# A change to a kernel

A Trainium2 kernel in raw Bass. Each change is traced through the code before it is run; then its result is given, and at the end why.

## The inputs

From the reference program:

~~~python
D_MODEL = 2048
BATCH = 1
SEQ = 128
DEPTH = 1
DEC_BATCH = 1
DEC_SEQ = 256
PAST_LEN = 128
GRID_W = 64
HEAD_DIM = 128
D_MIX = D_MODEL
D_ATTN = D_MIX // 2
D_CONV = D_MIX - D_ATTN
N_HEADS = D_ATTN // HEAD_DIM
N_KV_HEADS = 2
GQA_GROUP = N_HEADS // N_KV_HEADS
D_KV = N_KV_HEADS * HEAD_DIM
CONV_WIDTH = 3
N_EXPERTS = 16
EC_CAPACITY_FACTOR = 2
D_FF_EXPERT = D_MODEL // 2
Q_BLOCK = 128
ROPE_THETA = 10000.0
RMS_EPS = 1e-6
D_IN_PROJ = D_ATTN + 2 * D_KV + 3 * D_CONV
N_MOD = 6
kernel_name = "hybrid_attn_shortconv_ec_moe_dit_step"
_drawn_inputs = setup_inputs
def setup_inputs(seed: int = 0) -> dict:
    key = jax.random.key(seed)
    ks = jax.random.split(key, 24)
    f32 = jnp.float32
    nrm = lambda k, shape, s: jax.random.normal(k, shape, f32) * s
    d_in_s = D_MODEL ** -0.5
    return {
        "x_prompt": nrm(ks[0], (BATCH, SEQ, D_MODEL), 1.0),
        "x_sample": nrm(ks[1], (DEC_BATCH, DEC_SEQ, D_MODEL), 1.0),
        "cache_k": nrm(ks[2], (DEC_BATCH, DEPTH, PAST_LEN, N_KV_HEADS, HEAD_DIM), 1.0),
        "cache_v": nrm(ks[3], (DEC_BATCH, DEPTH, PAST_LEN, N_KV_HEADS, HEAD_DIM), 1.0),
        "c": nrm(ks[4], (DEC_BATCH, D_MODEL), 1.0),
        "c_ctx": nrm(ks[5], (D_MODEL,), 1.0),
        "w_ada": nrm(ks[6], (DEPTH, D_MODEL, N_MOD * D_MODEL), 0.5 * d_in_s),
        "b_ada": nrm(ks[7], (DEPTH, N_MOD * D_MODEL), 0.02),
        "g_norm1": 1.0 + nrm(ks[8], (DEPTH, D_MODEL), 0.02),
        "w_in": nrm(ks[9], (DEPTH, D_MODEL, D_IN_PROJ), d_in_s),
        "g_q": 1.0 + nrm(ks[10], (DEPTH, HEAD_DIM), 0.02),
        "g_k": 1.0 + nrm(ks[11], (DEPTH, HEAD_DIM), 0.02),
        "conv_w": nrm(ks[12], (DEPTH, CONV_WIDTH, D_CONV), CONV_WIDTH ** -0.5),
        "g_attn_out": 1.0 + nrm(ks[13], (DEPTH, D_ATTN), 0.02),
        "g_conv_out": 1.0 + nrm(ks[14], (DEPTH, D_CONV), 0.02),
        "w_out": nrm(ks[15], (DEPTH, D_MIX, D_MODEL), D_MIX ** -0.5),
        "g_norm2": 1.0 + nrm(ks[16], (DEPTH, D_MODEL), 0.02),
        "w_router": nrm(ks[17], (DEPTH, D_MODEL, N_EXPERTS), d_in_s),
        "w_gate": nrm(ks[18], (DEPTH, N_EXPERTS, D_MODEL, D_FF_EXPERT), d_in_s),
        "w_up": nrm(ks[19], (DEPTH, N_EXPERTS, D_MODEL, D_FF_EXPERT), d_in_s),
        "w_down": nrm(ks[20], (DEPTH, N_EXPERTS, D_FF_EXPERT, D_MODEL), D_FF_EXPERT ** -0.5),
    }
def setup_inputs(seed=0):
    import zlib
    import numpy as np
    out = dict(_drawn_inputs(seed))
    spreads = {}
    factors = {'g_norm1': 2.997, 'g_q': 8.0, 'g_attn_out': 8.0, 'g_conv_out': 8.0, 'g_norm2': 8.0}
    for name, (base, spread) in spreads.items():
        noise = np.random.default_rng([zlib.crc32(name.encode()), seed]).standard_normal(out[name].shape)
        drawn = base * np.exp(spread * noise) if base else spread * noise
        out[name] = __import__('jax').numpy.asarray(drawn.astype(out[name].dtype))
    for name, factor in factors.items():
        out[name] = (out[name] * factor).astype(out[name].dtype)
    return out
~~~

## The kernel

This version passes the check below. Parts that the changes do not touch are left out, as marked.

~~~python
from contextlib import ExitStack
import numpy as np
import concourse.bass as bass
from concourse import mybir
F32 = mybir.dt.float32
F32R = mybir.dt.float32r
ALU = mybir.AluOpType
ACT = mybir.ActivationFunctionType
AX_X = mybir.AxisListType.X
P = 128
D = 2048
KC = D // P
T_CTX, T_LAT = 128, 256
T = T_CTX + T_LAT
NT = T // P
HD = 128
NH, NKV = 8, 2
GROUP = NH // NKV
D_ATTN = NH * HD
D_CONV = D - D_ATTN
AC = D_ATTN // P
CCH = D_CONV // P
D_KV = NKV * HD
N_MOD = 6
NE = 16
FF = D // 2
# ... lines 27 to 37 left out
BLK = 512
UC = 256
UNIT = 8 * UC
RAW = 3
PARTS = 2
# ... lines 43 to 56 stand in the diff
ADDED = range(HERE, KC)
# ... lines 58 to 64 stand in the diff
SPARED = [35, 36]
PIECES = [(0, (k,)) for k in range(KC)] + [(1, (k,)) for k in range(KC)] + [(2, (2 * n, 2 * n + 1)) for n in range(KC // 2)]
PIECE_ENDS = [KC, 2 * KC, 2 * KC + KC // 2]
PIECE_SEM = [k % A_BUFS for k in range(KC)] + [k % B_BUFS for k in range(KC)] + 2 * [7, 8, 0, 1]
# ... lines 69 to 77 left out
CTX_UNITS = NH // 2
ATT_UNITS = CTX_UNITS + NH
# ... lines 80 to 90 left out
FIRST_BANKS = [1, 2, 5, 6]
# ... lines 92 to 106 left out
def build(nc, x_prompt, x_sample, cache_k, cache_v, c, c_ctx, w_ada, b_ada, g_norm1, w_in, g_q, g_k, conv_w,
          g_attn_out, g_conv_out, w_out, g_norm2, w_router, w_gate, w_up, w_down, consts,
          y_prompt, y_sample, state_k, state_v):
    with ExitStack() as ctx:
        def sb(name, shape):
            return ctx.enter_context(nc.sbuf_tensor(name, shape, F32))
        def sem(name):
            return ctx.enter_context(nc.semaphore(name))
# ... lines 115 to 140 left out
        mixT = mix[:, :].rearrange("p (k t) -> p k t", k=KC)
# ... lines 142 to 167 left out
        cu = cu_flat.rearrange("p (j t) -> p j t", j=2)
# ... lines 169 to 190 left out
        ada_buf = [ring[:, 7, 0:D], ring[:, 7, D:2 * D]]
        added_up = [ring[:, 6, 0:D], ring[:, 6, D:2 * D]]
        added_up_3 = [res[:, 0:D], res[:, D:2 * D]]
        early_up = [res[:, D:2 * D], res[:, 2 * D:3 * D]]
        chunk_3 = res[:, 2 * D:3 * D]
        x_copy = nc.dram_tensor("x_copy", (X_PARTS, P, X_PART), F32).ap()
# ... lines 197 to 202 left out
        cond = early[:, 0:32 * KC].rearrange("p (k n) -> p k n", k=KC)
# ... lines 204 to 235 left out
        g2_slots = res[:, KC * PW:KC * PW + D]
# ... lines 237 to 254 left out
        bank = [psum[:, i, :] for i in range(8)]
# ... lines 256 to 260 left out
        raw_landed = [sem(f"raw_landed{n}") for n in range(RAW)]
        hi_ready, lo_ready, unit_used = sem("hi_ready"), sem("lo_ready"), sem("unit_used")
        h_hi, h_parts_ready = sem("h_hi"), sem("h_parts_ready")
        normed, mix_hi = sem("normed"), sem("mix_hi")
# ... lines 265 to 271 stand in the diff
        moe_used, half_used, up_half_used = sem("moe_used"), sem("half_used"), sem("up_half_used")
        vec_turned, vec_ready, cond_ready = sem("vec_turned"), sem("vec_ready"), sem("cond_ready")
        x_turned, x_out_dve, x_out_act = sem("x_turned"), sem("x_out_dve"), sem("x_out_act")
        sq_ready, sq_added, sums_done = sem("sq_ready"), sem("sq_added"), sem("sums_done")
        var_ready, std_ready, inv_ready = sem("var_ready"), sem("std_ready"), sem("inv_ready")
        gains_ready, mod_rows_out, mod_turned, mod_read = sem("gains_ready"), sem("mod_rows_out"), sem("mod_turned"), sem("mod_read")
        h_dve, h_act = sem("h_dve"), sem("h_act")
        qkv_acc, qkv_out = sem("qkv_acc"), sem("qkv_out")
        conv_acc, conv_out = sem("conv_acc"), sem("conv_out")
        qk_ready, qk_turned, qkT_ready = sem("qk_ready"), sem("qk_turned"), sem("qkT_ready")
        score_done, max_ready, exp_done, prob_ready = sem("score_done"), sem("max_ready"), sem("exp_done"), sem("prob_ready")
        prob_turned, probT_ready, o_done, o_out = sem("prob_turned"), sem("probT_ready"), sem("o_done"), sem("o_out")
# ... lines 284 to 306 left out
        ada_rows = w_ada[0]
# ... lines 308 to 314 left out
        U_QKV = 2 * o_b // UC
        U_CONV = 2 * 3 * D_CONV // UC
        U_OUT = 2 * D // UC
        U_ALL = U_QKV + U_CONV + U_OUT
# ... lines 319 to 336 left out
        def _(sp):
            for n in range(NT):
                src = x_prompt[0] if n == 0 else x_sample[0, (n - 1) * P:n * P, :]
                sp.dma_start(x_rows[:, n, :], src).then_inc(x_in[n], 16)
            def piece_load(n):
# ... lines 342 to 347 left out
                if b < 2:
                    src = ada_rows[ks[0] * P:(ks[0] + 1) * P, 0:2 * D].rearrange("p (m n) -> p m n", m=2)[:, :, col:col + width]
                    sp.dma_start(piece_buf(n).rearrange("p (m n) -> p m n", m=2), src).then_inc(piece_in[PIECE_SEM[n]], 16)
                else:
                    for m in range(2):
                        src = ada_rows[ks[0] * P:(ks[-1] + 1) * P, m * D + col:m * D + col + width].rearrange("(k p) n -> p k n", p=P)
                        dst = piece_buf(n)[:, m * len(ks) * width:(m + 1) * len(ks) * width]
                        sp.dma_start(dst.rearrange("p (k n) -> p k n", n=width), src).then_inc(piece_in[PIECE_SEM[n]], 16)
# ... lines 356 to 358 left out
            def unit_load(u, src, half, col, more=0):
                unit_start(u, more)
                sp.dma_start(raw_unit(u).rearrange("p (k n) -> p k n", n=UC), src[:, 8 * half:8 * half + 8, bass.ds(col, UC)])\
# ... lines 362 to 372 left out
            def x_save(n):
                sp.dma_start(x_copy[n], res[:, n * X_PART:(n + 1) * X_PART]).then_inc(x_saved, 16)
            for u in range(U_Q, U_QKV):
# ... lines 376 to 382 left out
            def perm_move(m):
                sp.wait_ge(mod_rows_out, ORDER.index(m) + 1)
                for j in range(4):
                    for n in range(2):
# ... lines 387 to 397 stand in the diff
                dst = ring[:, slot, :].rearrange("p (k n) -> p k n", k=4)
                sp.dma_start(dst, src[:, q % 2 * 4:q % 2 * 4 + 4, :]).then_inc(moe_landed[q], 16)
            for s in range(U_CONV + U_OUT):
                if s < U_CONV:
                    unit_load(U_QKV + s, in_rows, s % 2, s // 6 * UC + (o_u, o_c, o_b)[s % 6 // 2])
                else:
                    b, half = OUT_UNITS[s - U_CONV]
                    unit_load(U_QKV + s, out_rows, half, b * UC)
                if s == CONV_ADDS[0]:
                    chunk_load(0)
                if s in FIRST_AT:
                    sp.wait_ge(unit_used, U_QKV + U_CONV)
                    first_load(FIRST_AT[s])
                if s - 4 in CONV_ADDS[:-1]:
                    chunk_load(CONV_ADDS.index(s - 4) + 1)
                if s - 4 == 18:
                    perm_move(4)
                if s - 4 == CONV_SUMS + 1:
                    sp.wait_ge(summed_3, 1)
                    sp.dma_start(res[:, 0:X_EARLY * X_PART].rearrange("p (n t) -> p n t", n=X_EARLY), x_copy[0:X_EARLY].rearrange("n p t -> p n t")).then_inc(x_back, 16)
                    perm_move(3)
                if s == X_LATE_AT:
                    sp.wait_ge(add_done, EARLY + 2)
                    sp.dma_start(res[:, X_EARLY * X_PART:].rearrange("p (n t) -> p n t", t=X_PART), x_copy[X_EARLY:].rearrange("n p t -> p n t")).then_inc(x_back, 16)
            def expert_load(pair, q, sub=None, mats=MATS, quarter=None):
                what, e = mats[q // 2]
                part, slot = q % 2, WIDE_AT[q % WIDE]
                if what == "d":
                    src = down_rows[bass.ds(pair * 2 * FF + e * FF + part * BLK, BLK), :].rearrange("(p j) n -> p j n", j=4)
                else:
                    src = (gate_rows if what == "g" else up_rows)[bass.ds(pair * 2 * D + e * D + part * 1024, 1024), :]\
                        .rearrange("(p k) n -> p k n", k=8)
                rows = src.shape[1]
# ... lines 431 to 434 left out
                sp.dma_start(dst[:, lo:hi, :], src[:, lo:hi, :]).then_inc(first_landed if quarter == 0 else moe_landed[q % WIDE], 16)
# ... lines 436 to 444 left out
            for slot in FIRST_LOADS:
                if slot == 7:
                    sp.wait_ge(add_done, 2 * len(ADDED))
                if slot == 6:
                    sp.wait_ge(ada_free, 2 + ADA_USES)
                if slot == 0:
                    sp.wait_ge(lo_ready, U_ALL)
                if slot == 1:
                    sp.wait_ge(unit_used, U_ALL - 1)
                if slot == 2:
                    sp.wait_ge(unit_used, U_ALL)
# ... lines 456 to 490 left out
            for b, (col, width) in enumerate(TAIL):
                cols = slice(col, col + width)
                sp.wait_ge(last_out, NT * b + 1)
                sp.dma_start(y_prompt[0, :, cols], y_rows[:, 0, cols]).then_inc(y_stored, 16)
                sp.wait_ge(last_out, NT * (b + 1))
                sp.dma_start(y_sample[0, :, cols].rearrange("(n p) d -> p n d", p=P), y_rows[:, 1:NT, cols]).then_inc(y_stored, 16)
            sp.wait_ge(y_stored, 16 * 2 * len(TAIL))
        @block.gpsimd
        def _(pool):
            nc.gpsimd.memset(ones, 1.0).then_inc(ada_free, 1)
            nc.gpsimd.memset(cond, 0.0).then_inc(ada_free, 1)
# ... lines 502 to 505 left out
            def ada_load(m, k, j, added=False):
                if added:
                    pool.wait_ge(add_done, 2 * (k - 2 - ADDED[0]) + 2)
                else:
                    pool.wait_ge(ada_free, k + (KC * STREAM.index(m) + 1))
                pool.dma_start(ada_buf[j], ada_rows[bass.ds(k * P, P), m * D:(m + 1) * D]).then_inc(ada_landed[j], 16)
# ... lines 512 to 517 left out
            pool.wait_ge(unit_used, U_ALL - 1)
            nc.gpsimd.memset(aff2, -1.0).then_inc(padded, 1)
        @block.tensor
        def _(pe):
# ... lines 522 to 558 left out
            def start_sums():
                width = BLOCKS[2][1]
                for n in range(2):
                    for j in range(4):
                        cols = slice(j * width // 2, (j + 1) * width // 2)
# ... lines 564 to 573 left out
            for n in range(PIECE_ENDS[0]):
# ... lines 575 to 577 left out
                if n == KC // 2 - 1:
                    pe.wait_ge(ada_free, 2)
# ... lines 580 to 583 left out
            def event(m, k):
                i = STREAM.index(m)
                if k < KC:
                    t = KC * i + k
                    if k == 0 and i:
                        pe.wait_ge(mod_read, i)
                    pe.wait_ge(ada_landed[t % 2], 16 * (t // 2 + 1))
                    ada(bank[0], k, ada_buf[t % 2], k == 0).then_inc(ada_free, 1)
# ... lines 592 to 594 left out
            def partition_sums(out, sums, first, done):
                for n in range(2):
                    for j in range(4):
                        last = mm(out[32 * j:32 * j + 32, :], add_rows_of[:, 1 - n:33 - n], sums[n][:, j * BLK:(j + 1) * BLK], first and n == 0, n == 1)
                last.then_inc(done, 1)
# ... lines 600 to 605 left out
            for k in range(KC):
# ... lines 607 to 610 left out
                for t in range(NT):
# ... lines 612 to 620 left out
                    if k % 2 and t == NT - 1:
                        last.then_inc(unit_used, 1)
# ... lines 623 to 630 left out
            for u in range(U_Q, U_QKV):
                pe.wait_ge(lo_ready, u + 1)
                for kk in range(4):
# ... lines 634 to 642 left out
                    if kk == 3:
                        last.then_inc(unit_used, 1)
# ... lines 645 to 662 left out
            def unit(n):
                ctx_unit = n < CTX_UNITS
                h = 2 * n if ctx_unit else n - CTX_UNITS
# ... lines 666 to 689 left out
            def values(n):
                queries, keys, v = unit(n)
                pe.wait_ge(probT_ready, n + 1)
                if n:
                    pe.wait_ge(o_out, n)
                for j, vj in enumerate(v):
                    last = mm(bank[7][:, 0:2 * P], vj, probT[:, j, :], j == 0, j == len(v) - 1)
                last.then_inc(o_done, 1)
# ... lines 698 to 707 left out
            for s in range(U_CONV):
                u, g = U_QKV + s, s // 2 * 2
                pe.wait_ge(lo_ready, u + 1)
                for j in range(2):
                    if s and s % 2 == 0:
                        pe.wait_ge(conv_out, g + j - 1)
                    last = half_chunk(u, j, s % 2, lambda hh, k: hp[:, hh, k, :])
                    if j == 1:
                        last.then_inc(unit_used, 1)
                    elif s % 2:
                        last.then_inc(conv_acc, 1)
                if s in SETS_CONV:
# ... lines 720 to 726 stand in the diff
                    pe.wait_ge(mod_rows_out, ORDER.index(3) + 1)
                    turn_mod(bank[7], mod_rows[0])
                if 0 <= s - ATT < NT:
# ... lines 730 to 743 left out
            for n in range(4):
                b, half = OUT_UNITS[n]
                u = U_QKV + U_CONV + n
                pe.wait_ge(lo_ready, u + 1)
                for j in range(2):
                    if n == 0:
                        pe.wait_ge(conv_out, 23 + j)
                    last = half_chunk(u, j, half, mixed, mix_wait if b == 0 and j == 0 else None, FIRST_BANKS[2 * b + j])
                    if j == 1:
                        last.then_inc(unit_used, 1)
                    elif half:
# ... lines 755 to 758 left out
            def out_half(b, half):
                u = U_QKV + U_CONV + 2 * b + half
                pe.wait_ge(lo_ready, u + 1)
                for j in range(2):
# ... lines 763 to 765 left out
                    if j == 1:
                        last.then_inc(unit_used, 1)
                    elif half:
                        last.then_inc(out_acc, 1)
            def router(chunks):
                for k in chunks:
                    j = 32 * (k % 4)
                    pe.wait_ge(x1_ready, k + 1)
                    for n, (lo, hi) in enumerate(COLS):
# ... lines 775 to 785 left out
            def sums(squares, n):
# ... lines 787 to 791 left out
            sums(ssum2, 0)
            router(range(KC - 1, KC)).then_inc(logits_done, 1)
            pe.wait_ge(sq2_ready, KC)
            sums(sq2[1], 1).then_inc(sums_done, 1)
# ... lines 796 to 805 left out
            turn_groups(range(5), rows_src, rows_banks, rows_turned, rows_free)
            pe.wait_ge(aff_ready, 1)
            for h in range(2):
                last = nc.tensor.transpose(bank[3][0:RT, h * P:(h + 1) * P], aff2[:, h, :], ident[:, :])
# ... lines 810 to 817 stand in the diff
                last = nc.tensor.transpose(bank[2][:, h * RT:(h + 1) * RT], rank[:, h * P:(h + 1) * P], ident[0:RT, 0:RT])
            last.then_inc(rank_turned, 1)
            def gather_rows(out, q, kks):
                for kk in kks:
# ... lines 822 to 843 left out
            def down(slot, e, part):
                for j in range(4):
                    rows = actT[:, j * P + part * ES:j * P + (part + 1) * ES]
                    for c in range(4):
                        row = ES * (c % 2 ^ e)
                        off = j % 2 * D + c * BLK
# ... lines 850 to 855 left out
            def down_full(n):
                for jj in range(2):
                    pe.wait_ge(full_landed[2 * n + jj], 32)
                    for b, (col, width) in enumerate(TAIL):
# ... lines 860 to 918 left out
            def round_of(i, first=False, last_pair=False, turns_res=False):
# ... lines 920 to 925 left out
                for q in range(WIDE if first else 0, 2 * len(mats)):
# ... lines 927 to 934 left out
                    if part == 0 and what == "d":
                        if e == 1:
                            if first:
                                pe.wait_ge(mod_read, N_MOD - 2)
# ... lines 939 to 1019 left out
        def _(act_e):
            a = act_e
            def copy(out, in_):
                return nc.scalar.activation(out, in_, ACT.Copy)
            a.dma_start(ident[:, :], consts[:, C_ID:C_ID + P]).then_inc(ident_in, 16)
            for src, row, n in ((c, V_C, 16), (c_ctx.rearrange("(a d) -> a d", a=1), V_CTX, 16), (g_norm1, V_G1, 16),
                                (g_norm2, V_G2, 16), (g_attn_out, V_GA, AC), (g_conv_out, V_GC, CCH)):
                a.dma_start(vec_rows[row:row + n, :], src[0].rearrange("(k p) -> k p", p=P)).then_inc(small_in, 16)
# ... lines 1028 to 1037 left out
            a.wait_ge(ada_free, 2)
            nc.scalar.activation(cond[:, :, 0], vecT[:, V_CTX:V_CTX + KC], ACT.Silu)
            nc.scalar.activation(cond[:, :, 1], vecT[:, V_C:V_C + KC], ACT.Silu).then_inc(cond_ready, 1)
# ... lines 1041 to 1052 left out
            def hi_part(u):
                if u >= PARTS:
                    a.wait_ge(unit_used, u - PARTS + 1)
                a.wait_ge(raw_landed[u % RAW], 16 * (u // RAW + 1))
                copy(w_part(u, 0), raw_unit(u)).then_inc(hi_ready, 1)
            def h_block(b, first, more):
                first_k, end_k = BLOCKS[b][0] // P, sum(BLOCKS[b]) // P
                a.wait_ge(gains_ready, b + 1)
                for k in range(first_k + 1, end_k, 2):
                    for n, (lo, hi) in enumerate(COLS):
# ... lines 1063 to 1084 left out
            a.dma_start(perm_vec[:, 0:2, :].rearrange("p m (a b) -> p m a b", a=2),
                        b_ada[0, 3 * D:5 * D].rearrange("(m a p b) -> p m a b", m=2, a=2, p=P)).then_inc(vecs_in, 16)
# ... lines 1087 to 1090 left out
            for n in range(2 * NT):
                if n < 2 * NT - 1:
                    a.wait_ge(qkv_acc, n + 1)
                else:
                    a.wait_ge(unit_used, U_Q)
                copy(q_rows[:, n // 2, n % 2 * BLK:(n % 2 + 1) * BLK], bank[1 + n][:, :]).then_inc(qkv_out, 1)
            for u in range(U_Q, U_QKV):
                hi_part(u + 1)
                root(stat[:, 0:2 * NT])
            for t in range(NT):
                if t < NT - 1:
                    a.wait_ge(qkv_acc, 2 * NT + t)
                else:
                    a.wait_ge(unit_used, U_QKV)
                copy(kv_rows[:, t, :], bank[4 + t][:, :]).then_inc(qkv_out, 1)
            def csq(m):
                a.wait_ge(conv_out, m // 2 * 6 + m % 2 + 5)
# ... lines 1108 to 1115 stand in the diff
                    a.wait_ge(qk_ready, 5)
                    a.wait_ge(qkv_out, 3 * NT)
                    a.dma_start(state_k[0, 0].rearrange("s h d -> s (h d)"), kv_rows[:, 0, 0:D_KV]).then_inc(state_out, 16)
# ... lines 1119 to 1130 left out
                if 0 <= n < ATT_UNITS:
# ... lines 1132 to 1134 left out
                    for i in range(2):
                        src = bank[3][:, i * P:(i + 1) * P] if n < CTX_UNITS else bank[3 + i][:, 0:3 * P]
                        last = nc.scalar.activation(prob[:, i, 0:P if n < CTX_UNITS else 3 * P], src, ACT.Exp,
# ... lines 1138 to 1140 left out
                if 0 <= n < ATT_UNITS:
                    a.wait_ge(prob_turned, n + 1)
                    if n:
                        a.wait_ge(o_done, n)
                    if n < CTX_UNITS:
                        last = copy(probT[:, 0, :], bank[5][:, 0:2 * P])
                    else:
                        copy(probT[:, 0:2, :], bank[5][:, :].rearrange("p (j t) -> p j t", j=2))
                        last = copy(probT[:, 2, :], bank[6][:, 0:T_LAT])
# ... lines 1150 to 1155 stand in the diff
                    if n < CTX_UNITS:
                        last = nc.scalar.activation(sq[0][:, 0:2 * P].rearrange("p (h t) -> p h t", h=2), mixT[:, 2 * n:2 * n + 2, 0:P], ACT.Square)
                    else:
                        last = nc.scalar.activation(sq[0][:, P:T], mixT[:, n - CTX_UNITS, P:T], ACT.Square)
                    last.then_inc(osq_ready, 1)
# ... lines 1161 to 1166 stand in the diff
                    a.wait_ge(state_out, 32)
                    for k in range(AC // 2) if s == ATT_END + 2 else range(AC // 2, AC):
                        a.wait_ge(normed, k + 1)
                        copy(ap[:, 0, k, :], mixT[:, k, :]).then_inc(mix_hi, 1)
            root(ssum[1])
            for k in range(CCH):
# ... lines 1173 to 1175 left out
                copy(cp[:, 0, k, :], mixT[:, AC + k, :]).then_inc(mix_hi, 1)
                if k == 1:
                    hi_part(U_QKV + U_CONV + 2)
# ... lines 1179 to 1183 left out
            for s in range(1, U_OUT + 1):
                if 1 < s < U_OUT - 1:
                    hi_part(U_QKV + U_CONV + s + 1)
# ... lines 1187 to 1249 left out
        def _(v):
            ch = Chain(v, dve_chain)
            tt, ts, stt = nc.vector.tensor_tensor, nc.vector.tensor_scalar, nc.vector.scalar_tensor_tensor
# ... lines 1253 to 1261 left out
            for k in range(KC):
# ... lines 1263 to 1265 left out
                else:
                    v.wait_ge(sq_added, k)
                    tt(ssum1, ssum1, sq1[k % 2], ALU.add).then_inc(sq_added, 1)
            roots = [0]
            def invert_root(out, sums, n, done=None):
                roots[0] += 1
                ts(out, sums, 1.0 / n, EPS, ALU.mult, ALU.add).then_inc(var_ready, 1)
# ... lines 1273 to 1287 left out
            def mod_out(m):
                done = ORDER.index(m) + 1
                v.wait_ge(mod_turned, done)
                src = bank[{3: 7, 5: 5}.get(m, 0)][:, :].rearrange("p (c j n) -> p j c n", c=4, j=4)
# ... lines 1292 to 1294 left out
                ins.then_inc(mod_read, 1)
                v.wait_ge(mod_read, done)
            def gains(which, scale_m, row, chunks, done):
                lo, hi = chunks
                stt(gain[:, which, lo:hi, :], mod3[:, scale_m * KC + lo:scale_m * KC + hi, :], 1.0,
                    vecT[:, row + lo:row + hi].unsqueeze(2).to_broadcast([P, hi - lo, 2]), ALU.add, ALU.mult).then_inc(gains_ready, 1)
# ... lines 1301 to 1305 left out
            def h_block(b, first, more):
# ... lines 1307 to 1312 left out
                src = bank[7][:, 0:width // 2].rearrange("p (i j c) -> p j i c", i=half, j=4)
                for m in range(2):
                    at = m * KC + first_k
                    last = tt(mod3[:, at:at + 2 * half, :].rearrange("p (h i) n -> p h i n", h=2), src[:, 2 * m:2 * m + 2, :, 0:2],
                              biasT[:, at:at + 2 * half].rearrange("p (h i) -> p h i", h=2).unsqueeze(3).to_broadcast([P, 2, half, 2]), ALU.add)
# ... lines 1318 to 1333 left out
            def piece_add(n):
# ... lines 1335 to 1337 left out
                for kk, k in enumerate(PIECES[n][1]):
                    for cc in range(2):
                        done = 4 * SPARED.index(n) + 2 * kk + cc
                        sums = spared_sums[cc].rearrange("p (m n) -> p m n", m=2)
                        if done < 2:
                            ts(sums, rows[:, :, kk, :], cond[:, k, cc:cc + 1], None, ALU.mult).then_inc(spared_added, 1)
                        else:
                            v.wait_ge(spared_added, done - 1)
                            stt(sums, rows[:, :, kk, :], cond[:, k, cc:cc + 1], sums, ALU.mult, ALU.add).then_inc(spared_added, 1)
# ... lines 1347 to 1353 left out
            def prep(b):
                src, g0 = (q_rows[:, :, b * UC:(b + 1) * UC], 0) if b < 4 else (kv_rows[:, :, 0:D_KV], HD)
                rows = src.rearrange("p t (h d) -> p t h d", d=HD)
# ... lines 1357 to 1361 left out
                sums = stat[:, 0:2 * NT]
                ch.link(tt(squares, rows, rows, ALU.mult))
                ch.link(nc.vector.tensor_reduce(sums.rearrange("p (t h) -> p t h", t=NT), squares, AX_X, ALU.add))
                invert_root(sums, sums, HD)
                ch.link(tt(rows, rows, sums.rearrange("p (t h) -> p t h", t=NT).unsqueeze(3).to_broadcast(shape), ALU.mult))
# ... lines 1367 to 1369 left out
                for axis in range(2):
# ... lines 1371 to 1378 left out
                    last = tt(x2, ta[2], ta[3], ALU.add)
# ... lines 1380 to 1383 left out
            def after_events(place):
                for m, k in EVENT_SETS[place]:
                    if k == KC - 1:
                        v.wait_ge(ada_free, 2 + KC * (STREAM.index(m) + 1))
                        copy(mod_rows[0], bank[0][:, :]).then_inc(mod_rows_out, 1)
# ... lines 1389 to 1403 stand in the diff
                    k, n = ADDED[i // 2], i % 2
                    t = 2 * KC + k
                    rows, sums = ada_buf[t % 2], added_up[n]
                    v.wait_ge(ada_landed[t % 2], 16 * (t // 2 + 1))
                    if i < 2:
                        ts(early_up[n], rows, cond[:, k, n:n + 1], None, ALU.mult).then_inc(add_done, 1)
                    elif i < EARLY:
                        v.wait_ge(add_done, i - 1)
                        stt(early_up[n], rows, cond[:, k, n:n + 1], early_up[n], ALU.mult, ALU.add).then_inc(add_done, 1)
                    elif i < EARLY + 2:
                        v.wait_ge(unit_used, U_QKV + U_CONV)
                        v.wait_ge(add_done, i - 1)
                        stt(sums, rows, cond[:, k, n:n + 1], early_up[n], ALU.mult, ALU.add).then_inc(add_done, 1)
                    else:
                        v.wait_ge(add_done, i - 1)
                        stt(sums, rows, cond[:, k, n:n + 1], sums, ALU.mult, ALU.add).then_inc(add_done, 1)
                adds[0] += count
            for n in range(U_QKV - U_Q):
                lo_part(U_Q + n + 1)
                prep(n)
            def taps(m):
                j = m % 2
                tap = [vecT[:, V_TAP + w * CCH + m:V_TAP + w * CCH + m + 1] for w in range(3)]
                v.wait_ge(conv_out, m // 2 * 6 + m % 2 + 4)
                ch.link(ts(cv, cu[:, j, :], tap[1], None, ALU.mult))
                for lo, hi in COLS:
                    last = stt(cv[:, lo + 1:hi], cu[:, j, lo:hi - 1], tap[0], cv[:, lo + 1:hi], ALU.mult, ALU.add)
                ch.link(last)
                for lo, hi in COLS:
# ... lines 1433 to 1446 stand in the diff
                    m = b // 3 * 2 + j
                    tt(mixT[:, AC + m, :], src, cv, ALU.mult).then_inc(conv_out, 1)
                    if j == 0:
                        taps(m + 1)
            def csq_add(m):
# ... lines 1452 to 1454 left out
                else:
                    v.wait_ge(csq_added, m)
                    tt(ssum[1], ssum[1], sq[1], ALU.add).then_inc(csq_added, 1)
            def mix_lo(k):
                v.wait_ge(mix_hi, k + 1)
                parts, n = (ap, k) if k < AC else (cp, k - AC)
                tt(parts[:, 1, n, :], mixT[:, k, :], parts[:, 0, n, :].bitcast(F32), ALU.subtract).then_inc(mix_ready, 1)
            def attn_norm(chunks):
                for k in chunks:
                    stt(mixT[:, k, :], mixT[:, k, :], vecT[:, V_GA + k:V_GA + k + 1], ssum[0], ALU.mult, ALU.mult)\
                        .then_inc(normed, 1)
            for s in range(U_CONV + 1):
                if s and s % 2 == 0:
                    conv_chunk(s // 2 - 1, 1)
                if s == U_CONV:
                    v.wait_ge(conv_out, 24)
# ... lines 1471 to 1473 left out
                if 0 <= n < ATT_UNITS:
                    v.wait_ge(score_done, n + 1)
                    if n < CTX_UNITS:
# ... lines 1477 to 1481 left out
                    ts(stat[:, 12:14], stat[:, 10:12], -SCALE, None, ALU.mult).then_inc(max_ready, 1)
                if s < U_CONV:
                    lo_part(U_QKV + s + 1)
                    if s - 1 in SETS_CONV:
                        after_events(SETS_CONV[s - 1])
                    if s == CONV_SUMS + 1:
                        v.wait_ge(summed_3, 1)
# ... lines 1489 to 1494 left out
                if 0 <= n < ATT_UNITS:
                    v.wait_ge(exp_done, n + 1)
                    ch.link(nc.vector.reciprocal(stat[:, 16:18], stat[:, 14:16]))
                    keys = P if n < CTX_UNITS else 3 * P
                    for i in range(2):
                        last = ts(prob[:, i, 0:keys], prob[:, i, 0:keys], stat[:, 16 + i:17 + i], None, ALU.mult)
# ... lines 1501 to 1511 stand in the diff
                    elif n < CTX_UNITS:
                        v.wait_ge(osq_added, n)
                        ch.link(tt(sq[0][:, 0:P], sq[0][:, 0:P], sq[0][:, P:2 * P], ALU.add))
                        tt(ssum[0][:, 0:P], ssum[0][:, 0:P], sq[0][:, 0:P], ALU.add).then_inc(osq_added, 1)
                    elif n == CTX_UNITS:
                        copy(ssum[0][:, P:T], sq[0][:, P:T]).then_inc(osq_added, 1)
                    else:
                        v.wait_ge(osq_added, n)
                        tt(ssum[0][:, P:T], ssum[0][:, P:T], sq[0][:, P:T], ALU.add).then_inc(osq_added, 1)
# ... lines 1521 to 1536 left out
                if s in CONV_ADDS:
                    chunk_add(CONV_ADDS.index(s))
                ada_add(EARLY_ADDS.get(s, 0))
            lo_part(U_QKV + U_CONV + 1)
            v.wait_ge(sums_done, 3)
            invert_root(ssum[1], bank[4][:, 0:T], D_CONV)
            for k in range(CCH):
                stt(mixT[:, AC + k, :], mixT[:, AC + k, :], vecT[:, V_GC + k:V_GC + k + 1], ssum[1], ALU.mult, ALU.mult)\
# ... lines 1545 to 1547 left out
                if k == 2:
                    lo_part(U_QKV + U_CONV + 2)
            mix_lo(KC - 1)
            ch.link(nc.vector.memset(ssum2, 0.0))
            v.wait_ge(x_back, 16)
            def x1_chunk(c):
                if (c + 1) * T > X_EARLY * X_PART:
                    v.wait_ge(x_back, 32)
                if c % 2 == 0:
                    v.wait_ge(out_acc, c // 2 + 1)
                else:
                    v.wait_ge(unit_used, U_QKV + U_CONV + (3 + c // 2 if c < 4 else c + 1))
                src = bank[FIRST_BANKS[c] if c < 4 else 1 + c % 2]
                for n, (lo, hi) in enumerate(COLS):
                    last = stt(xT[:, c, lo:hi], src[:, lo:hi], mod3[:, 2 * KC + c, n:n + 1], xT[:, c, lo:hi],
                               ALU.mult, ALU.add)
                last.then_inc(x1_ready, 1)
            def sq2_add(c):
# ... lines 1566 to 1568 left out
                tt(ssum2, ssum2, sq2[c % 2], ALU.add).then_inc(sq2_added, 1)
            def router():
# ... lines 1571 to 1574 left out
                for m in range(2):
                    last = tt(perm_raw[:, m, :, :], perm_raw[:, m, :, :], perm_vec[:, m, :].unsqueeze(1).to_broadcast([P, 2, KC]), ALU.add)
                ch.link(last)
                stt(perm_raw[:, 1, :, :], perm_raw[:, 1, :, :], 1.0, perm_vec[:, 2, :].unsqueeze(1).to_broadcast([P, 2, KC]),
                    ALU.add, ALU.mult).then_inc(perm_ready, 1)
                for n in range(2):
                    tt(wr_gain3[n], wr, gain[:, 1, :, n:n + 1].to_broadcast([P, KC, NE]), ALU.mult)
                for n in range(2):
                    ch.link(tt(shift_prod.rearrange("p (k e) -> p k e", k=KC), wr,
                               mod3[:, 3 * KC:4 * KC, n:n + 1].to_broadcast([P, KC, NE]), ALU.mult))
                    ch.link(nc.vector.tensor_reduce(shift_sum[:, n, :], shift_prod.rearrange("p (k e) -> p e k", k=KC), AX_X, ALU.add))
                copy(shift_sum[:, 2, :], shift_sum[:, 1, :]).then_inc(router_ready, 1)
            for s in range(1, U_OUT + 1):
# ... lines 1588 to 1592 left out
                if 1 < s < U_OUT - 1:
                    lo_part(U_QKV + U_CONV + s + 1)
                for c in DRAINED[s]:
                    if c % 2 == 0:
                        x1_chunk(c)
# ... lines 1598 to 1604 stand in the diff
            copy(lg_parts[:, T_CTX:T], bank[6][:, T_CTX:T]).then_inc(logits_out, 1)
            v.wait_ge(sums_done, 4)
            roots[0] += 1
            ts(rstd2, bank[4][:, 64:64 + NT], 1.0 / D, EPS, ALU.mult, ALU.add).then_inc(var_ready, 1)
# ... lines 1609 to 1611 left out
            ch.link(nc.vector.tensor_reduce(lg, parts[:, :, 0:NE, :], AX_X, ALU.add))
# ... lines 1613 to 1616 left out
            ch.link(tt(lg, lg, bank[4][:, 0:NT * NE].rearrange("p (t e) -> p t e", t=NT), ALU.add))
# ... lines 1618 to 1620 left out
            ch.link(nc.vector.tensor_reduce(r_small[:, 3:6], lg, AX_X, ALU.add))
# ... lines 1622 to 1639 left out
            ch.link(ts(mask, work, 0.0, None, ALU.is_lt))
            ch.link(nc.vector.tensor_tensor_scan(rank, mask, mask, 0.0, ALU.add, ALU.bypass))
            stt(rank, rank, rank_off[0:RT], mask, ALU.add, ALU.mult).then_inc(rank_ready, 1)
# ... lines 1643 to 1664 left out
            def xs_out(i, quarters):
                v.wait_ge(perm_ready, 1)
                for q in quarters:
                    v.wait_ge(gathered, 4 * i + (q + 1))
                    src = bank[4 + q][:, :].rearrange("p (k e s) -> p k e s", k=4, e=2)
                    dst = xs[:, 4 * q:4 * q + 4, :].rearrange("p k (e s) -> p k e s", e=2)
                    for n, (lo, hi) in enumerate(((0, CAP_CTX), (CAP_CTX, ES))):
                        scale = perm_raw[:, 1, n, 4 * q:4 * q + 4].unsqueeze(2).unsqueeze(3).to_broadcast([P, 4, 2, hi - lo])
                        tt(dst[:, :, :, lo:hi], src[:, :, :, lo:hi], scale, ALU.mult).then_inc(xs_scaled, 1)
                    for n, (lo, hi) in enumerate(((0, CAP_CTX), (CAP_CTX, ES))):
                        shift = perm_raw[:, 0, n, 4 * q:4 * q + 4].unsqueeze(2).unsqueeze(3).to_broadcast([P, 4, 2, hi - lo])
                        v.wait_ge(xs_scaled, 8 * i + (2 * q + n - 1))
                        last = tt(dst[:, :, :, lo:hi], dst[:, :, :, lo:hi], shift, ALU.add)
                    last.then_inc(xs_ready, 1)
            def first_rows(gathered_in, kks, done):
# ... lines 1680 to 1682 left out
                src = gathered_in[:, :].rearrange("p (k e s) -> p k e s", k=4, e=2)
# ... lines 1684 to 1691 left out
            def add(k, b):
# ... lines 1693 to 1701 left out
            def weights_by_slot(i, n, out):
                v.wait_ge(give_turned, 2 * i + (n + 1))
                nc.vector.tensor_reduce(out, bank[2 + n][:, 0:T], AX_X, ALU.add)
                ts(pickT[n][:, :], bank[2 + n][:, 0:T], 0.0, None, ALU.is_gt).then_inc(giveT_ready, 1)
# ... lines 1706 to 1731 left out
            v.wait_ge(ada_free, 2 + ADA_USES)
# ... lines 1733 to 1751 left out
            def add_rows(sends):
                for n in sends:
# ... lines 1754 to 1756 left out
                    tt(rows, bank[ROW_BANKS[n]][:, :], rows, ALU.add).then_inc(row_added, 1)
# ... lines 1758 to 1767 left out
            def y_scale(b):
                first, width = TAIL[b]
                v.wait_ge(moe_used, LAST + 2 * len(LAST_MATS) + b + 1)
                cols = slice(first, first + width)
                stt(y_all[:, cols], bank[TAIL_BANKS[b]][:, 0:width], slot_aff_last, g2_slots[:, cols], ALU.mult, ALU.mult).then_inc(tail_y, 1)
            def y_rest(b):
                first, width = TAIL[b]
                v.wait_ge(tail_hi, b + 1)
                cols = slice(first, first + width)
                tt(y_lo[:, cols], y_all[:, cols], y_hi[:, cols].bitcast(F32), ALU.subtract).then_inc(y_last, 1)
            def result(b, tiles):
                first, width = TAIL[b]
                for t in tiles:
                    v.wait_ge(sent, 16 * (PAIRS - 2) + NT * b + t + 1)
                    rows = y_rows[:, t, first:first + width]
                    tt(rows, bank[SENDS[NT * b + t]][:, 0:width], rows, ALU.add).then_inc(last_out, 1)
# ... lines 1784 to 1794 left out
    half = HD // 2
# ... lines 1796 to 1800 left out
        rows = ang[n * P:(n + 1) * P]
# ... lines 1802 to 1824 left out
~~~

## The check

Each version is built for the chip and then run in the instruction-level simulator with its race detector on. The run must end, and the outputs must be finite and agree with the reference within bounds. A version can fail by a data race, a semaphore race, a deadlock, NaN or inf, wrong values, a read of memory that it has not written, or a refusal by the build. The simulator fills memory that was never written with NaN and refuses most reads of bytes that still belong to an earlier tile. The race detector takes semaphore waits and drains, with what follows from them, as order. Queue order serves between TensorE's matmuls and transposes, except in the row-tile case below; on another engine it does not order a compute instruction's write after an earlier compute instruction's read, whatever the distance. It also counts as data races, when nothing orders them, two engines on one PSUM bank and 32-partition quadrant, reads included; two matmuls from different row tiles of one tiling mode into one bank and quadrant; and two Pool instructions in which different Q7 cores both read or both write the same 16 partitions, the cores being counted from each operand's start partition. A wait on an engine's compute instruction covers its earlier compute instructions. Most reads of SBUF or PSUM bytes last written under another tensor's name are refused, padding included.

## Change 1, to the kernel above

~~~diff
--- before.py
+++ after.py
@@ -43,14 +43,14 @@
 BANK = 512
 COLS = [(0, T_CTX), (T_CTX, T)]
 STREAM = [2, 4, 5]
-HERE = 0
+HERE = 1
 EVENT_SETS = [[(m, k) for k in range(first, min(first + 2, KC + 1 if m < N_MOD - 1 else HERE))]
               for m in STREAM for first in range(0, KC + 1 if m < N_MOD - 1 else HERE, 2)]
 SETS_Q = [(14, 2)]
 SETS_KV = [(1, 3), (3, 2)]
-SETS_CONV = {s: 3 + n for n, s in enumerate([0, 1, 3, 4, 6, 7, 9, 10, 12, 13, 15, 16, 17, 18, 19])}
+SETS_CONV = {s: 3 + n for n, s in enumerate([0, 1, 3, 4, 6, 7, 9, 10, 12, 13, 15, 16, 17, 18, 19, 21])}
 ORDER = [2, 4, 3, 5]
-CONV_ADDS = [0, 1, 2, 3, 5, 7, 8, 9, 10, 12, 13, 14, 15, 16, 17, 18]
+CONV_ADDS = list(range(1, KC + 1))
 CONV_SUMS = 19
 X_PARTS = 6
 X_PART = KC * T // X_PARTS
@@ -58,7 +58,7 @@
 EARLY_ADDS = {20: 2, 21: 2, 22: 2}
 EARLY = 6
 X_EARLY, X_LATE_AT = 2, 30
-ADDS_AT = {s: 2 for s in (2, 4, 5, 6, 7, 8, 9, 10, 11, 12, 13)} | {3: 1, 14: 3}
+ADDS_AT = {s: 2 for s in (2, 4, 5, 7, 8, 9, 10, 11, 12, 13)} | {3: 1, 14: 3}
 ADA_USES = 2 * KC + HERE + 1
 BLOCKS = [(0, 768), (768, 768), (1536, 512)]
 A_BUFS, B_BUFS = 8, 9
@@ -265,7 +265,8 @@
         ada_landed = [sem("ada_landed0"), sem("ada_landed1")]
         ada_free = sem("ada_free")
         ones_set, add_done = sem("ones_set"), sem("add_done")
-        x_saved, x_back, chunk_in, add_done_3, summed_3 = sem("x_saved"), sem("x_back"), sem("chunk_in"), sem("add_done_3"), sem("summed_3")
+        x_saved, x_back, add_done_3, summed_3 = sem("x_saved"), sem("x_back"), sem("add_done_3"), sem("summed_3")
+        chunk_in = [sem("chunk_in0"), sem("chunk_in1")]
         moe_landed = [sem(f"moe_landed{n}") for n in range(WIDE)]
         tail_landed = [[sem(f"tail_landed{n}_{half}") for half in range(2)] for n in range(len(TAIL))]
         full_landed = [sem(f"full_landed{n}") for n in range(2 * FULL)]
@@ -387,11 +388,13 @@
                         sp.dma_start(perm_raw[64 * (j % 2):64 * (j % 2) + 64, m - 3, n, 8 * (j // 2):8 * (j // 2) + 8],
                                      mod_rows[0][32 * j + n:32 * j + n + 1, :]).then_inc(perm_moved, 16)
             def chunk_load(k):
-                if k:
-                    sp.wait_ge(add_done_3, 2 * k)
-                else:
-                    sp.wait_ge(x_saved, 16 * X_PARTS)
-                sp.dma_start(chunk_3, ada_rows[k * P:(k + 1) * P, 3 * D:4 * D]).then_inc(chunk_in, 16)
+                for half in range(2):
+                    if k:
+                        sp.wait_ge(add_done_3, 4 * (k - 1) + 2 * half + 2)
+                    else:
+                        sp.wait_ge(x_saved, 16 * X_PARTS)
+                    cols = slice(half * D // 2, (half + 1) * D // 2)
+                    sp.dma_start(chunk_3[:, cols], ada_rows[k * P:(k + 1) * P, 3 * D:4 * D][:, cols]).then_inc(chunk_in[half], 16)
             def first_load(slot):
                 q = WIDE_AT.index(slot // 2 * 2)
                 src = (up_rows if slot % 2 else gate_rows)[q // 2 * 1024:(q // 2 + 1) * 1024, :].rearrange("(p k) n -> p k n", k=8)
@@ -720,7 +723,7 @@
                     events(SETS_CONV[s])
                 if s == CONV_SUMS:
                     pe.wait_ge(ones_set, 3)
-                    pe.wait_ge(add_done_3, 2 * KC)
+                    pe.wait_ge(add_done_3, 4 * KC)
                     pe.wait_ge(o_out, ATT_UNITS)
                     partition_sums(bank[7], added_up_3, True, summed_3)
                 if s == CONV_SUMS + 1:
@@ -810,8 +813,7 @@
             last.then_inc(aff_turned, 1)
             turn_groups(range(5, 12), rows_src, rows_banks, rows_turned, rows_free)
             pe.wait_ge(add_done, 2 * len(ADDED))
-            pe.wait_ge(mod_read, 2)
-            partition_sums(bank[0], added_up, True, ada_free)
+            partition_sums(bank[0], added_up, False, ada_free)
             pe.wait_ge(rows_out, 8)
             pe.wait_ge(rank_ready, 1)
             for h in range(2):
@@ -1108,8 +1110,18 @@
                 if m:
                     a.wait_ge(csq_added, m)
                 nc.scalar.activation(sq[1], mixT[:, AC + m, :], ACT.Square).then_inc(csq_ready, 1)
+            def conv_copy(b, j):
+                if j == 0:
+                    if b:
+                        a.wait_ge(conv_out, 2 * b)
+                    a.wait_ge(conv_acc, b + 1)
+                else:
+                    a.wait_ge(unit_used, U_QKV + 2 * b + 2)
+                copy(cu[:, j, :], bank[1 + j][:, 0:T]).then_inc(conv_out, 1)
             for s in range(U_CONV + 1):
                 hi_part(U_QKV + s + 1)
+                if s % 6 == 2:
+                    conv_copy(s // 2 - 1, 1)
                 if s == 0:
                     root(stat[:, 0:2 * NT])
                 if s == 1:
@@ -1150,6 +1162,11 @@
                     last.then_inc(probT_ready, 1)
                 n = s - ATT - 6
                 if 0 <= n < ATT_UNITS:
+                    a.wait_ge(o_done, n + 1)
+                    if n < CTX_UNITS:
+                        copy(mixT[:, 2 * n:2 * n + 2, 0:P], bank[7][:, 0:2 * P].rearrange("p (h t) -> p h t", h=2)).then_inc(o_out, 1)
+                    else:
+                        copy(mixT[:, n - CTX_UNITS, P:T], bank[7][:, 0:2 * P]).then_inc(o_out, 1)
                     a.wait_ge(o_out, n + 1)
                     if n:
                         a.wait_ge(osq_added, n)
@@ -1161,6 +1178,8 @@
                 if s and s % 6 == 0:
                     csq(s // 3 - 2)
                     csq(s // 3 - 1)
+                if s % 6 == 1:
+                    conv_copy(s // 2, 0)
                 if s == ATT_END + 1:
                     root(ssum[0])
                 if s in (ATT_END + 2, ATT_END + 3):
@@ -1389,15 +1408,18 @@
                     if k == KC:
                         mod_out(m)
             def chunk_add(k):
-                v.wait_ge(chunk_in, 16 * (k + 1))
                 if k == 0:
                     v.wait_ge(x_saved, 16 * X_PARTS)
-                for n in range(2):
-                    if k == 0:
-                        ts(added_up_3[n], chunk_3, cond[:, k, n:n + 1], None, ALU.mult).then_inc(add_done_3, 1)
-                    else:
-                        v.wait_ge(add_done_3, 2 * k + n - 1)
-                        stt(added_up_3[n], chunk_3, cond[:, k, n:n + 1], added_up_3[n], ALU.mult, ALU.add).then_inc(add_done_3, 1)
+                for half in range(2):
+                    cols = slice(half * D // 2, (half + 1) * D // 2)
+                    v.wait_ge(chunk_in[half], 16 * (k + 1))
+                    for n in range(2):
+                        sums, rows = added_up_3[n][:, cols], chunk_3[:, cols]
+                        if k == 0:
+                            ts(sums, rows, cond[:, k, n:n + 1], None, ALU.mult).then_inc(add_done_3, 1)
+                        else:
+                            v.wait_ge(add_done_3, 4 * (k - 1) + 2 * half + n + 1)
+                            stt(sums, rows, cond[:, k, n:n + 1], sums, ALU.mult, ALU.add).then_inc(add_done_3, 1)
             adds = [0]
             def ada_add(count):
                 for i in range(adds[0], adds[0] + count):
@@ -1433,14 +1455,14 @@
                     last = stt(cv[:, lo:hi - 1], cu[:, j, lo + 1:hi], tap[2], cv[:, lo:hi - 1], ALU.mult, ALU.add)
                 ch.link(last)
             def conv_chunk(b, j):
+                if b % 3 == 0:
+                    return
                 src = bank[1 + j][:, 0:T]
                 if j == 0:
                     v.wait_ge(conv_acc, b + 1)
                 else:
                     v.wait_ge(unit_used, U_QKV + 2 * b + 2)
-                if b % 3 == 0:
-                    copy(cu[:, j, :], src).then_inc(conv_out, 1)
-                elif b % 3 == 1:
+                if b % 3 == 1:
                     v.wait_ge(conv_out, 2 * b + j - 1)
                     tt(cu[:, j, :], src, cu[:, j, :], ALU.mult).then_inc(conv_out, 1)
                 else:
@@ -1501,11 +1523,6 @@
                     last.then_inc(prob_ready, 1)
                 n = s - ATT - 6
                 if 0 <= n < ATT_UNITS:
-                    v.wait_ge(o_done, n + 1)
-                    if n < CTX_UNITS:
-                        copy(mixT[:, 2 * n:2 * n + 2, 0:P], bank[7][:, 0:2 * P].rearrange("p (h t) -> p h t", h=2)).then_inc(o_out, 1)
-                    else:
-                        copy(mixT[:, n - CTX_UNITS, P:T], bank[7][:, 0:2 * P]).then_inc(o_out, 1)
                     v.wait_ge(osq_ready, n + 1)
                     if n == 0:
                         tt(ssum[0][:, 0:P], sq[0][:, 0:P], sq[0][:, P:2 * P], ALU.add).then_inc(osq_added, 1)
@@ -1598,7 +1615,7 @@
                 for c in DRAINED[s - 1]:
                     if c < KC - 2:
                         sq2_add(c)
-                if s == 10:
+                if s == 6:
                     router()
                 ada_add(ADDS_AT.get(s, 0))
             v.wait_ge(logits_done, 1)
~~~

### Trace

1. Hunks in order.
   - Constants: `HERE` 0→1, one more entry in `SETS_CONV` (s=21), `CONV_ADDS` 1..16, `ADDS_AT` without 6.
   - Semaphores: `chunk_in` becomes two.
   - SP `chunk_load`: two column halves of `chunk_3`.
   - PE: `add_done_3` threshold 4·KC; `partition_sums(bank[0], …, False)` and its `mod_read` wait removed.
   - ACT: new `conv_copy` (banks 1 and 2 → `cu`, `conv_out`) and the o copies (bank 7 → `mixT`, `o_out`).
   - DVE: `chunk_add` by halves, `conv_chunk` returns for b%3==0, o copies removed, `router()` at s=6 instead of 10.

2. Event sets. Streams 2 and 4 give 9 sets each, and stream 5 with `HERE=1` gives range(0,1,2), one set `[(5,0)]`: 19 in all, indices 0..18. `SETS_CONV` has 16 entries, 3..18, so set 17 (ending (4,16)) stays at s=19 and set 18 runs at s=21. On DVE, `after_events(18)` at s=22 has k=0, which matches neither KC-1 nor KC.

3. Event (5,0): t=32, waits `mod_read`≥2. `mod_out(4)` runs on DVE at s=20 and raises it to 2, so reads of bank 0 are over before the new write. It waits `ada_landed[0]`≥16·17; buffer 0 loads t=0,2,…,32 are 17. The load waits `ada_free`≥0+33, meaning 2 memsets plus uses 0..30, so buffer 0's last reader is done. Total `ada_free` is 2+32+1+1=36 = 2+`ADA_USES` (34).

4. Loads after it. Chunk 1 (t=33) waits 34, i.e. use 31. Chunk 2 overwrites the buffer that PE reads in (5,0): as an ordinary load it waits 2+33=35, which is exactly that use; as `added` it would wait add_done≥0. The loop choosing `added` (lines 512-517) is left out. The formula `2 * (k - 2 - ADDED[0]) + 2` means "chunk k-2 added", so it is meaningful only from k=3; for k=3 it gives 2, chunk 1's two adds. The printed lines show no wrong choice.

5. Could DVE at s=21, adding chunk 2, wait for PE at s=21 in a cycle? PE at s=21 needs `lo_ready` of unit 21, made by DVE at s=20, has no `conv_out` wait at odd s, and runs its event before the attention part. There is no cycle. Adds: 6 early + 10·2+1+3=24, total 30 = 2·15 = `2 * len(ADDED)`. `i//2` reaches 14, inside `ADDED`. `early_up` overlays `added_up_3[1]` and `chunk_3`, and DVE waits `summed_3` at s=20 before the first write.

6. Bank 0 with first=False. (5,0) starts with flag `k == 0`, clearing bits; `partition_sums` then must add. The Trainium skill's PSUM page says a matmul without first_mm adds where the bit is set, and the bit is per quadrant and column; both groups fill rows 32j..32j+31. Could another matmul clear bank 0 between? Printed users afterwards name banks 1 to 7. `rows_banks` is hidden, but the old code opened bank 0 right after `turn_groups` without a `rows_out` wait, so a transposed group there would already have raced with its reader. The row order also agrees: cond column n lands in row n, and `add_rows_of[:, 1-n:33-n]` selects row n. The removed `mod_read` wait is repeated by event (5,0) earlier on PE.

7. `chunk_load`/`chunk_add`. `add_done_3` counts per chunk: half0 n0, n1, half1 n0, n1. Load k half h waits 4(k-1)+2h+2: chunk k-1's two reads of that half. k=1: 2 and 4; k=15: 58 and 60. The accumulate waits 4(k-1)+2h+n+1, its own previous write: k=1,h=1,n=1 → 4; k=15,h=0,n=0 → 57. Each half's semaphore has one DMA in flight, and 16(k+1) is exact. Final 64 = `4 * KC`.

8. Timing: chunk_load(0) at SP s=1, DVE chunk_add(0) at s=1. chunk_load(1) at SP s=5 needs chunk_add(0); its DVE reader is at s=2. chunk_load(15) at s=19 waits 60 from DVE s=15, reader at DVE s=16. PE waits for 64 at s=19, supplied at DVE s=16, so it closes.

9. `conv_copy`. b=0: (0,0) at ACT s=1 waits `conv_acc`≥1 (PE s=1); (0,1) at s=2 waits `unit_used` U_QKV+2, the same. PE s=2 waits `conv_out`≥1 for bank 1 and ≥2 for bank 2, so no bank conflict. Old users of `cu` bytes on DVE precede lo_part(U_QKV+1), which PE s=1 awaited.
   b=3: (3,0) at s=7 waits `conv_out`≥6, covering both `taps` and the earlier products; (3,1) at s=8 follows on the same engine after that wait. Last, b=9: s=19 and s=20, waiting ≥18.

10. Is `conv_out`, now raised by two engines, a semaphore race? Value 3 comes from DVE (1,0), which waits `conv_acc`≥2 from PE s=3, after PE s=2 waited ≥2: so both ACT increments precede. Value 7 is from ACT after its wait ≥6. Value 9 is DVE (4,0) after PE s=9, after PE s=8 waited ≥7 and ≥8. Each count has one possible maker. DVE's products wait 2b+j-1: 1, 2, 7, 8, the matching copy.

11. ACT cycle: PE s=8 needs ACT's end of s=7. That iteration waits only for PE work up to s=7 in the printed lines, and `hi_part(8)` needs units through 6. The `csq` waits of ≥5 and ≥6 at s=6 are met by DVE at the start of its s=6. No cycle appears.

12. The o copies. ACT waits `o_done` n+1, copies bank 7, increments `o_out`, then waits `o_out` n+1 before `Square`: the same-engine read is ordered. PE `values(n)` waits `o_out` n, and the sums into bank 7 wait 12. DVE later reads `mixT` after `osq_ready`, which follows the copies; `osq_ready` also implies the removed `o_done` wait. ScalarE may read PSUM and write fp32 SBUF.

13. `router()` at s=6. Its opening waits (1571-1574) and the placement of `wr_gain3`, `shift_prod` and `wr` are left out. `perm_move(4)` and `perm_move(3)` are issued by SP at s=22 and 24, well before out step 6, and modulation 3 is finished in the conv loop. No printed line shows a conflict; this is the residual doubt.

14. Forecast: every printed count closes. The riskiest new accesses are ACT's write of `cu` in (3,0), closed by `a.wait_ge(conv_out, 2 * b)`, and the accumulation onto bank 0 held open from s=21, closed by first=False and the absence of another visible user. The change is expected to pass, with hidden aliasing under the earlier `router()` as the main risk.

Verdict before the run: it passes the check (chance of passing: 77 in 100).

### Result

The version passed the check. It also gave the right result on a Trainium2 chip.

## Why change 1 passed

A near version failed with a semaphore race:

~~~text
SemaphoreRace: DVE (I-6609) waits for semaphore $137 chunk_in >= 48, which can be met by SP (I-189) (incremented it to 48) and also by SP (I-191) (incremented it to 64): on hardware the wait may pass after either.
~~~

From that version to this one:

~~~diff
--- before.py
+++ after.py
@@ -266,5 +266,6 @@
         ada_free = sem("ada_free")
         ones_set, add_done = sem("ones_set"), sem("add_done")
-        x_saved, x_back, chunk_in, add_done_3, summed_3 = sem("x_saved"), sem("x_back"), sem("chunk_in"), sem("add_done_3"), sem("summed_3")
+        x_saved, x_back, add_done_3, summed_3 = sem("x_saved"), sem("x_back"), sem("add_done_3"), sem("summed_3")
+        chunk_in = [sem("chunk_in0"), sem("chunk_in1")]
         moe_landed = [sem(f"moe_landed{n}") for n in range(WIDE)]
         tail_landed = [[sem(f"tail_landed{n}_{half}") for half in range(2)] for n in range(len(TAIL))]
@@ -394,5 +395,5 @@
                         sp.wait_ge(x_saved, 16 * X_PARTS)
                     cols = slice(half * D // 2, (half + 1) * D // 2)
-                    sp.dma_start(chunk_3[:, cols], ada_rows[k * P:(k + 1) * P, 3 * D:4 * D][:, cols]).then_inc(chunk_in, 16)
+                    sp.dma_start(chunk_3[:, cols], ada_rows[k * P:(k + 1) * P, 3 * D:4 * D][:, cols]).then_inc(chunk_in[half], 16)
             def first_load(slot):
                 q = WIDE_AT.index(slot // 2 * 2)
@@ -1412,5 +1413,5 @@
                 for half in range(2):
                     cols = slice(half * D // 2, (half + 1) * D // 2)
-                    v.wait_ge(chunk_in, 16 * (2 * k + half + 1))
+                    v.wait_ge(chunk_in[half], 16 * (k + 1))
                     for n in range(2):
                         sums, rows = added_up_3[n][:, cols], chunk_3[:, cols]
~~~

The place most likely to break is the split of `chunk_load` into two half-row DMAs. Chunk 1's halves wait `add_done_3` for 2 and 4. DVE's own adds on chunk 0 have raised it to 4 before DVE reaches its wait for chunk 1, so both halves can be in flight there.

In the near version both halves increment one `chunk_in`. Chunk 0 brings it to 32, and DVE waits `16 * (2 * k + half + 1)` = 48 for chunk 1's first half. The message says SP I-189 (to 48) or I-191 (to 64) can meet that wait. The rule broken, that a DMA's increment which a wait does not count must be ordered after the wait or after the DMA increments it counts, is read from the message. The Trainium skill's DMA page gives the chip's reason: with two DMAs in flight on one semaphore, a later one's engine completions can fill the count early.

Here `chunk_in[half]` with `v.wait_ge(chunk_in[half], 16 * (k + 1))` closes it. The next load of the same half waits `add_done_3` for 4(k-1)+2·half+2, after both of DVE's reads of that half, which themselves followed its landing. So each semaphore has one DMA in flight.

The kernel before the change used one `chunk_in` safely: it issued one DMA per chunk, the next after `2 * k` adds.

The trace in hindsight. Step 7 decided it: one DMA in flight per half's semaphore and an exact 16(k+1), the very point on which the near version failed. Its counts hold: 2 and 4 for k=1, 58 and 60 for k=15, 64 at the end.

Among the waits that step 11 leaves out is `conv_out`≥8 of PE s=8, which `conv_copy(3, 1)` raises at ACT s=8, after `hi_part(U_QKV + 9)`. Both need PE only through s=7, so for this wait the step's conclusion holds.

Steps 4, 6, 9 and 13 rested partly on left-out lines: the choice of `added`, the contents of `rows_banks`, what shares bytes with `cu`, and the opening waits of `router()`. Step 6's argument that a transposed group in bank 0 would already have raced is a guess about those lines. The simulator pass settles these doubts for the check: no race, stale read or wrong sum arose from them. The chip run separately gave the right result.

To carry over. When one DMA is split into several that can be in flight together and are waited for one by one, check that each has its own completion semaphore, and that the next load on that semaphore is ordered after the previous one's completion or after the wait for it.
